# A change to a kernel

A Trainium2 kernel in raw Bass. Each change is traced through the code before it is run; then its result is given, and at the end why.

## The inputs

From the reference program:

~~~python
D_MODEL = 1024
BATCH = 1
SEQ = 1024
DEPTH = 2
N_MIXERS = 4
BLOCK = 128
CONV_K = 4
ROPE_THETA = 10000.0
EPS = 1e-6
LN_EPS = 1e-5
DEEPNORM_ALPHA = (2 * DEPTH) ** 0.25
DEEPNORM_BETA = (8 * DEPTH) ** -0.25
GDN_HEADS = 8
GDN_DK = 128
GDN_DV = 128
GDN_CHUNK = 64
GDN_QK = GDN_HEADS * GDN_DK
GDN_V = GDN_HEADS * GDN_DV
GDN_CONV = 2 * GDN_QK + GDN_V
GDN_IN = GDN_CONV + GDN_V + 2 * GDN_HEADS
SWA_HEADS = 16
SWA_KV_HEADS = 2
SWA_HD = 64
SWA_WINDOW = 128
SWA_Q = SWA_HEADS * SWA_HD
SWA_KV = SWA_KV_HEADS * SWA_HD
SWA_IN = SWA_Q + 2 * SWA_KV + SWA_Q
FOX_HEADS = 16
FOX_HD = 64
FOX_W = FOX_HEADS * FOX_HD
FOX_IN = 4 * FOX_W + FOX_HEADS
MLSTM_HEADS = 8
MLSTM_DQK = 64
MLSTM_DV = 128
MLSTM_CHUNK = 64
MLSTM_QKW = MLSTM_HEADS * MLSTM_DQK
MLSTM_V = MLSTM_HEADS * MLSTM_DV
MLSTM_IN = 2 * MLSTM_QKW + 3 * MLSTM_V + 2 * MLSTM_HEADS
kernel_name = "hybrid_interleaved_gdn_swa_fox_mlstm"
~~~

The reference program's inputs, by name, type and shape:

~~~text
x: float32 [1, 1024, 1024]
a_w_in: float32 [1, 1024, 4112]
a_conv: float32 [1, 4, 3072]
a_a_log: float32 [1, 8]
a_dt_bias: float32 [1, 8]
a_norm_g: float32 [1, 128]
a_w_out: float32 [1, 1024, 1024]
b_w_in: float32 [1, 1024, 2304]
b_sinks: float32 [1, 16]
b_w_out: float32 [1, 1024, 1024]
c_w_in: float32 [0, 1024, 4112]
c_f_bias: float32 [0, 16]
c_q_norm: float32 [0, 64]
c_k_norm: float32 [0, 64]
c_w_out: float32 [0, 1024, 1024]
d_w_in: float32 [0, 1024, 4112]
d_conv: float32 [0, 4, 1024]
d_gate_bias: float32 [0, 16]
d_norm_g: float32 [0, 128]
d_w_out: float32 [0, 1024, 1024]
ln_g: float32 [2, 1024]
ln_b: float32 [2, 1024]
~~~

## The kernel

This version passes the check below. Parts that the changes do not touch are left out, as marked.

~~~python
from contextlib import ExitStack
import numpy as np
import concourse.bass as bass
from concourse import mybir
F32 = mybir.dt.float32
F32R = mybir.dt.float32r
ALU = mybir.AluOpType
ACT = mybir.ActivationFunctionType
P = 128
SEQ = 1024
DM = 1024
NT = SEQ // P
NK = DM // P
HALF = 512
ALPHA = float(4 ** 0.25)
EPS = 1e-6
LN_EPS = 1e-5
NEG = -1e30
GH = 8
CONV_K = 4
QKV_TILES = 3 * GH
TILES = QKV_TILES + GH
GDN_IN = 4112
GATE_COL = 128 * TILES
QKV_GROUPS = 2 * QKV_TILES
SH = 16
HD = 64
KVH = 2
SWA_Z0 = 1280
SCALE = HD ** -0.5
UNITS = SH // 4 * NT
WR = 9
SLICES = 2 * NK
TOKEN_BANKS = (0, 1, 6, 7)
LOGIT_BANKS = ((2, 3), (1, 4))
GATE_BANK, VALUE_BANK, PROB_BANK = 0, 5, 6
PAIRS = UNITS // 2
PASSES = 3
GROUP = NK * PASSES
STEP = 3
AT_ROOTS, AT_SCALE, AT_OUT = 0.1277, 0.1535, 0.215
AT_VALUES = 0.2498
AT_TOKEN = (0.2269, 0.2663)
AT_MATRIX, AT_MATRIX_STEP = 0.2837, 0.0233
AT_BLOCKS, AT_INVERSE, AT_INVERSE_STEP = 0.4843, 0.504, 0.0197
AT_SCAN, AT_SCAN_STEP = 0.5696, 0.0238
LAST_BLOCKS, LAST_INVERSE, LAST_SCAN, LAST_SCAN_STEP = 0.2209, 0.3486, 0.4255, 0.0229
GATE_FROM = 18
GATE_SPLIT = 10
OUT_BANKS = (0, 2, 4, 0, 2, 0, 2, 0)
EARLY = (3, 1)
def slices_before(n, refill):
    if n < 2:
        return (2 * n, 2 * n + 1)
    if n < WR - 2:
        return (n + 2,)
    return range(WR, SLICES) if n == refill else ()
LAG_SCALAR = {"end": 1.7, "piece": 5.5, "A": 1.6, "B": 0.3, "M": 3.0, "T": 0.6, "L": 6.3}
LAG_VECTOR = {"piece": 0.9, "A": 0.1, "C": 0, "M": 0.8, "T": 1.9, "L": 7.5}
def plan(p, lag):
    if p < GH:
        groups = list(range(6 * p, 6 * p + 6))
    elif p == GH:
        groups = list(range(QKV_GROUPS, QKV_GROUPS + GATE_SPLIT))
    elif p == GH + 1:
        groups = list(range(QKV_GROUPS + GATE_SPLIT, 2 * TILES))
    else:
        groups = []
    last = 2 * TILES - 2
    events = []
    for i, g in enumerate(groups):
        t0 = GROUP * i
        for q in range(0, GROUP, STEP):
            events.append((t0 + q, 0, ("mm", g, q)))
        end = t0 + GROUP - 0.5
        events.append((end, 1, ("end", g, 0)))
        if g % 2 == 0 and g // 2 + 1 < TILES:
            events.append((t0 + 6.6, 1, ("weights", g // 2 + 1, 0)))
            if g // 2 + 2 < TILES:
                events.append((t0 + 15.9, 1, ("fetch", g // 2 + 2, 0)))
        if g % 2 == 0 and g // 2 + 1 < TILES:
            events.append((t0 + 6.8, 1, ("low", g // 2 + 1, 0)))
        for k in range(CONV_K if g < QKV_GROUPS else 2):
            if g < last:
                events.append((end + 0.58 + k * 6.95, 2, ("piece", g, k)))
            elif k == 0:
                events.append((end + 0.2, 2, ("piece", g, k)))
    span = GROUP * max(len(groups), 1)
    slots = []
    if 0 <= p - 3 < GH or 0 <= p - 2 < GH:
# ... lines 91 to 93 left out
    if p == GH + 2:
        slots += [(0.1 + 0.2 * k, ("W", k)) for k in range(EARLY[0])]
    if 0 <= p - 2 < GH:
        slots += [(AT_VALUES, ("VS", 0))]
# ... lines 98 to 115 left out
PLANS, SCALAR_PLANS, VECTOR_PLANS = ([plan(p, lag) for p in range(GH + 3)] for lag in ({}, LAG_SCALAR, LAG_VECTOR))
class Link:
    def __init__(self, eng, sem):
        self.eng, self.sem, self.n = eng, sem, 0
    def next(self, ins):
        ins.then_inc(self.sem, 1)
        self.n += 1
    def wait(self):
        self.eng.wait_ge(self.sem, self.n)
def hybrid_trunk(nc, x, a_w_in, a_conv, a_a_log, a_dt_bias, a_norm_g, a_w_out, b_w_in, b_sinks, b_w_out,
# ... lines 126 to 129 left out
    blocks_in = nc.dram_tensor("blocks_in", [2, NT * 4, 32, 32], F32).ap()
    gc_rows = nc.dram_tensor("gc_rows", [16, HALF], F32).ap()
    gc_heads = gc_rows.rearrange("(h a) (c j) -> h (a c) j", a=2, c=4)
    blocks_out = nc.dram_tensor("blocks_out", [2, NT * 4, 32, 32], F32).ap()
    ctx = ExitStack()
    with ctx:
        def sem(name):
            return ctx.enter_context(nc.semaphore(name))
        taken = [0]
        def sbuf(stack, name, shape, dt=F32):
            taken[0] += -(-4 * int(np.prod(shape[1:])) // 32) * 32
            return stack.enter_context(nc.sbuf_tensor(name, shape, dt))
        ps = ctx.enter_context(nc.psum_tensor("ps", [P, 8, HALF], F32))
# ... lines 143 to 149 left out
        def ring_buffers(slots, odd):
            for i in slots:
                qT[i] = sbuf(st, f"qT{i}", [P, SEQ])
                kT[i] = sbuf(st, f"kT{i}", [P, SEQ])
            nT[odd] = sbuf(st, f"nT{odd}", [P, NT, P])
        def chunk_buffers(odd):
            k_dec[odd] = sbuf(st, f"k_dec{odd}", [P, NT, P])
            v_tok[odd] = sbuf(st, f"v_tok{odd}", [P, NT, P])
            aT[odd] = sbuf(st, f"aT{odd}", [P, NT, P])
# ... lines 159 to 323 left out
        s_otev = sem("s_otev")
        L = []
        for i in range(2):
            L.append({n: sem(f"l{i}_{n}") for n in
                      ("ohi", "olo", "wohi", "wolo", "y", "params", "yev", "st", "sqrt", "dve", "ln",
                       "xtr", "xhi", "xlo")})
            L[i]["x"] = [sem(f"l{i}_x{j}") for j in range(2)]
            L[i]["o"] = [sem(f"l{i}_o{j}") for j in range(2)]
            L[i]["wr"] = [sem(f"l{i}_wr{j}") for j in range(2)]
        q_c = sem("q_const")
        q_small = sem("q_small")
        q_kvraw = sem("q_kvraw")
        q_kvhi = sem("q_kvhi")
        q_kvlo = sem("q_kvlo")
        q_slice = sem("q_slice")
        q_raw = [sem(f"q_raw{i}") for i in range(2)]
        q_hi = sem("q_hi")
        q_lo = sem("q_lo")
        q_group = sem("q_group")
        q_rope = sem("q_rope")
        q_dve = sem("q_dve")
        q_tr = sem("q_tr")
        q_tev = sem("q_tev")
        z_rawd = sem("z_rawd")
        z_his = sem("z_his")
        z_los = sem("z_los")
        z_group = sem("z_group")
        z_th = sem("z_th")
        z_t = sem("z_t")
        s_s = sem("s_s")
        s_logit = sem("s_logit")
        s_neg = sem("s_neg")
        s_e = sem("s_e")
        s_norm = sem("s_norm")
        s_pt = sem("s_pt")
        s_pe0 = sem("s_pe0")
        s_pe1 = sem("s_pe1")
        s_pv = sem("s_pv")
        s_ob = sem("s_ob")
        s_bg = sem("s_bg")
        wa_tiles = wa.rearrange("(k p) n -> p k n", p=P)
        wb_tiles = wb.rearrange("(k p) n -> p k n", p=P)
        kv_raw = ws_raw[:, :, :].rearrange("p a (b n) -> p (a b) n", b=2)
        block = ctx.enter_context(nc.Block())
        def bank_free(eng, g):
            if g < 0:
                eng.wait_ge(s_gev, g + 3)
            elif g < QKV_GROUPS:
                eng.wait_ge(s_evac, g + 1)
            else:
                eng.wait_ge(s_zt, g - QKV_GROUPS + 1)
        def channel_tile(w):
            return (w % 3) * GH + w // 3 if w < QKV_TILES else w
        @block.sync
        def _(sp):
            for t in range(NT):
                sp.dma_start(tok[:, t, :], x[0, t * P:(t + 1) * P, :]).then_inc(s_x[t], 16)
            sp.dma_start(bias2[:, 0, :], a_dt_bias[0].partition_broadcast(P)).then_inc(s_small, 16)
            sp.dma_start(bias2[:, 1, :], a_a_log[0].partition_broadcast(P)).then_inc(s_small, 16)
            sp.dma_start(norm_g[:, :], a_norm_g[0].rearrange("(p a) -> p a", a=1)).then_inc(s_small, 16)
            for i, buf in enumerate((qT[0], kT[0], qT[1])):
                sp.dma_start(buf[0:CONV_K, :], a_conv[0][:, DM * i:DM * (i + 1)]).then_inc(s_small, 16)
            sp.wait_ge(s_gr, 2)
            sp.dma_start(gc_rows.rearrange("r (c j) -> (r c) j", c=4), o_tok[0:64, 0, :]).then_inc(s_gio, 16)
            sp.wait_ge(s_gio, 16)
            def gc_broadcast(h):
                sp.dma_start(decay[:, :, :], gc_heads[h].partition_broadcast(P)).then_inc(s_gcb, 16)
# ... lines 391 to 410 left out
            def out_stage(i):
                s = L[i]
                for k in range(NK):
                    if i == 0 and k < 2:
                        sp.wait_ge(s_tr, 2 * GH)
                        sp.wait_ge(s_av, NT * (GH - 1))
                    if i == 1 and k == 0:
                        sp.wait_ge(z_los, NK)
                    if i == 1 and k == 1:
                        sp.wait_ge(z_group, 2 * (NK - 1))
                    if k >= 2:
                        sp.wait_ge(s["wolo"], k - 1)
                    sp.dma_start(wo_raw[:, k % 2, :], w_out[i][k * P:(k + 1) * P, :]).then_inc(s["wr"][k % 2], 16)
                sp.wait_ge(s["olo"], NK)
                sp.dma_start(lng[:, :], ln_g[i].partition_broadcast(P)).then_inc(s["params"], 16)
                sp.dma_start(lnb[:, :], ln_b[i].partition_broadcast(P)).then_inc(s["params"], 16)
                for t in range(NT):
                    if i == 0:
                        if t >= 2:
                            sp.wait_ge(s["yev"], 2 * (t - 1))
                        sp.dma_start(xres[:, t % 2, :], x[0, t * P:(t + 1) * P, :]).then_inc(s["x"][t % 2], 16)
                        if t == 3 or t == NT - 1:
                            b = t // 4
                            if b:
                                sp.wait_ge(q_kvlo, 1)
                            else:
                                sp.wait_ge(s_gated, 2 * GH)
                            sp.dma_start(kv_raw[:, :, :], wb_tiles[:, 4 * b:4 * b + 4, DM:DM + 2 * P])\
                              .then_inc(q_kvraw, 16)
                    else:
                        sp.wait_ge(s["ln"], t + 1)
                        sp.dma_start(out[0, t * P:(t + 1) * P, :], yr[:, t % 2, :]).then_inc(s["o"][t % 2], 16)
# ... lines 443 to 463 left out
        def _(pool):
# ... lines 465 to 477 left out
            def mask_decay(h):
                pool.wait_ge(s_gcb, 16 * (h + 1))
                pool.affine_select(out=decay[:, :, :], in_=decay[:, :, :], compare_op=ALU.is_ge, fill=NEG,
                                   base=0, pattern=[[0, NT], [1, P]], channel_multiplier=-1).then_inc(s_mask, 1)
# ... lines 482 to 509 left out
            def low_gate(j):
                pool.wait_ge(z_his, j + 1)
                if j == 0:
                    pool.wait_ge(q_lo, SLICES)
                if j >= 2:
                    pool.wait_ge(z_group, 2 * (j - 1))
                pool.tensor_tensor(z_lo[j % 2][:, :, :], z_raw[:, :, :], z_hi[j % 2][:, :, :].bitcast(F32),
                                   ALU.subtract).then_inc(z_los, 1)
            def apply_gate(j):
                pool.wait_ge(s_ob, NT // 2 * (j // 2 + 1))
                pool.wait_ge(z_t, 2 * (j + 1))
                pool.tensor_tensor(bT[:, j, :], zg[:, (j + 1) % 3, :], bT[:, j, :], ALU.mult).then_inc(s_bg, 1)
            low_gate(0)
# ... lines 523 to 531 left out
        def _(pe):
            pe.wait_ge(s_const, 6)
            def project(g, q):
# ... lines 535 to 540 left out
                for i in range(q, q + STEP):
                    k, j = i // PASSES, i % PASSES
                    lhs = (w_hi, w_hi, w_lo)[j][w % 2]
                    rhs = (act_hi, act_lo, act_hi)[j]
                    mm = pe.matmul(ps[:, g % 2, :], lhs[:, k, :], rhs[:, k, HALF * b:HALF * (b + 1)],
                                   start=(i == 0), stop=(i == GROUP - 1))
                if q + STEP == GROUP:
                    mm.then_inc(s_group, 1)
            def turn_input(t):
                pe.wait_ge(s_x[t], 16)
                for b in range(2):
                    n = 2 * t + b
                    if n >= 4:
                        pe.wait_ge(s_xlo, n - 3)
                    for k in range(4):
                        mm = pe.transpose(ps[:, 4 + n % 4, k * P:(k + 1) * P],
                                          tok[:, t, (4 * b + k) * P:(4 * b + k + 1) * P], ident[:, :])
                    mm.then_inc(s_xtr, 1)
            for t in range(NT):
                turn_input(t)
            pe.wait_ge(s_xlo, NT)
            for q in range(0, GROUP, STEP):
                project(-2, q)
            pe.wait_ge(s_small, 96)
# ... lines 565 to 569 left out
            pe.wait_ge(s_xlo, 2 * NT)
            for q in range(0, GROUP, STEP):
                project(-1, q)
            pe.wait_ge(s_gev, 2)
            for c in range(NT):
                mm = pe.transpose(ps[:, 3, 16 * c:16 * (c + 1)], gates[:, c * P:(c + 1) * P], ident[0:16, 0:16])
            mm.then_inc(s_gtr, 1)
            for q in range(0, GROUP, STEP):
                project(0, q)
            pe.wait_ge(s_gd, 3)
# ... lines 580 to 621 left out
            def level(h, i):
                n = nT[h % 2]
                if i == 0:
                    pe.wait_ge(s_xr, h + 1)
                    pe.wait_ge(s_m, NT * min(h + 2, GH))
                    if h >= 1:
                        pe.wait_ge(s_otev, 2 * h)
# ... lines 629 to 654 left out
            def with_state(h, c):
                if c == 0:
                    return
                cut = slice(c * P, (c + 1) * P)
                pe.wait_ge(s_state, 7 * h + c)
                pe.wait_ge(s_o, NT * h + c)
                pe.matmul(ps[:, 2, 0:P], kT[h % 3][:, cut], state[:, :], start=True, stop=True).then_inc(s_ks, 1)
                if 7 * h + c - 1 > 0:
                    pe.wait_ge(s_oq, 7 * h + c - 1)
                pe.matmul(ps[:, 3, 0:P], qT[h % 3][:, cut], state[:, :], start=True, stop=True).then_inc(s_qs, 1)
            def solve(h, c):
                if c == 0:
                    pe.wait_ge(s_xl, 2 * h + 2)
                    pe.wait_ge(s_vs, h + 1)
                    rhs = v_tok[h % 2][:, 0, :]
                else:
                    pe.wait_ge(s_resid, 7 * h + c)
                    rhs = resid[:, :]
                if 7 * h + c > 0:
                    pe.wait_ge(s_oq, 7 * h + c)
                pe.matmul(ps[:, 3, P:2 * P], xT[:, c, :], rhs, start=True, stop=True).then_inc(s_y, 1)
            def update(h, c):
                pe.wait_ge(s_vnew, NT * h + c + 1)
                if c == 0 and h >= 1:
                    pe.wait_ge(s_o, NT * h)
                if c < NT - 1:
                    pe.matmul(ps[:, 4, 0:P], k_dec[h % 2][:, c, :], v_new[:, :], start=True, stop=True)\
                      .then_inc(s_su, 1)
                pe.matmul(ps[:, 2, P:2 * P], aT[h % 2][:, c, :], v_new[:, :], start=True, stop=True)\
                  .then_inc(s_av, 1)
            def transpose_out(h):
                pe.wait_ge(s_oscaled, h + 1)
                pe.wait_ge(s_m, NT * min(h + 2, GH))
                for b in range(2):
                    for c in range(4):
                        mm = pe.transpose(ps[:, 5 + b, c * P:(c + 1) * P], o_tok[:, 4 * b + c, :], ident[:, :])
                    mm.then_inc(s_ot, 1)
            def out_step(i, t, k):
                for half in range(2):
                    for j in range(PASSES):
                        lhs = (act_hi, act_hi, act_lo)[j]
                        rhs = (wo_hi, wo_lo, wo_hi)[j][k]
                        mm = pe.matmul(ps[:, OUT_BANKS[t] + half, :], lhs[:, k, t * P:(t + 1) * P],
                                       rhs[:, HALF * half:HALF * (half + 1)],
                                       start=(k == 0 and j == 0), stop=(k == NK - 1 and j == PASSES - 1))
                if k == NK - 1:
                    mm.then_inc(L[i]["y"], 1)
            def out_pair(i, k):
                pe.wait_ge(L[i]["olo"], k + 1)
                pe.wait_ge(L[i]["wolo"], k + 1)
                if i == 0 and k == 0:
                    pe.wait_ge(s_zt, 2 * GH)
                    pe.wait_ge(s_o, NT * GH)
                out_step(i, 0, k)
                out_step(i, 1, k)
            for p, events in enumerate(PLANS):
                for kind, a, b in events:
                    if kind == "mm" and a > 0:
                        project(a, b)
                    elif kind == "W" and a == 0:
                        out_pair(0, 0)
                    elif kind == "T":
                        token_major(p - 1, a)
                    elif kind == "OT":
                        transpose_out(p - 3)
                    elif kind == "M" and a < NT:
                        scores(p - 1, a)
                    elif kind == "L":
                        level(b, a)
                    elif kind == "A":
                        with_state(b, a)
                    elif kind == "B":
                        solve(b, a)
                    elif kind == "C":
                        update(b, a)
            def project_step(n, k):
                bl, t = n // NT, n % NT
                w = (2 * P, HALF, HALF)[bl]
                sl = ((bl - 1) * NK + k) % WR
                hi, lo = (kv_hi[:, k, :], kv_lo[:, k, :]) if bl == 0 else (ws_hi[:, sl, :], ws_lo[:, sl, :])
                if k == 0:
                    if n < 2:
                        pe.wait_ge(L[0]["yev"], 2 * NT)
                        pe.wait_ge(q_kvlo, 2)
                    if bl == 0:
# ... lines 740 to 742 left out
                if bl >= 1 and t == 0:
                    pe.wait_ge(q_lo, (bl - 1) * NK + k + 1)
                for j in range(PASSES):
                    lhs = (act_hi, act_hi, act_lo)[j]
                    rhs = (hi, lo, hi)[j]
                    mm = pe.matmul(ps[:, TOKEN_BANKS[n % 4], 0:w], lhs[:, k, t * P:(t + 1) * P], rhs,
                                   start=(k == 0 and j == 0), stop=(k == NK - 1 and j == PASSES - 1))
                return mm
            def project_tokens(n):
                for k in range(NK):
                    mm = project_step(n, k)
                mm.then_inc(q_group, 1)
            def out_stage(i):
                s = L[i]
                def turn(t):
                    pe.wait_ge(s["ln"], t + 1)
                    for b in range(2):
                        n = 2 * t + b
                        if n >= 4:
                            pe.wait_ge(s["xlo"], n - 3)
                        elif n >= 2:
                            pe.wait_ge(s["yev"], 6)
                        for k in range(4):
                            mm = pe.transpose(ps[:, 4 + (n + 2) % 4, k * P:(k + 1) * P],
                                              tok[:, t, (4 * b + k) * P:(4 * b + k + 1) * P], ident[:, :])
                        mm.then_inc(s["xtr"], 1)
                before = (None, None, None, 0, 1, 3, 4, 5)
                for k in range(1 - i, NK):
                    out_pair(i, k)
                for t in range(2, NT):
                    if before[t] is not None:
                        pe.wait_ge(s["yev"], 2 * (before[t] + 1))
                    for k in range(NK):
                        out_step(i, t, k)
                    if i == 0:
                        for u in ((0,), (1,), (2, 3), (4,), (5,), (6,))[t - 2]:
                            turn(u)
                if i == 0:
                    project_tokens(0)
                    project_tokens(1)
                    turn(NT - 1)
            out_stage(0)
            def turn_tokens(n):
                pe.wait_ge(q_rope, n + 1)
                if n >= 2:
                    pe.wait_ge(q_tev, n - 1)
                for c in range(2 if n < NT else 4):
                    mm = pe.transpose(ps[:, 2 + n % 2, c * P:(c + 1) * P], qr[:, n % 2, c * P:(c + 1) * P], ident[:, :])
                mm.then_inc(q_tr, 1)
# ... lines 792 to 799 left out
                        if k < NK - 1:
                            mm.then_inc(q_slice, 1)
                elif n != last:
                    project_tokens(n)
                turn_tokens(n - 2)
            for n in (3 * NT - 2, 3 * NT - 1):
                turn_tokens(n)
            pe.wait_ge(q_tev, 3 * NT)
            pe.wait_ge(q_c, 6)
            def logits(u):
                jj, n = u // NT, u % NT
                if u >= 2:
                    pe.wait_ge(s_logit, u - 1)
                for i in range(4):
                    r = 64 * (i % 2)
                    mm = pe.matmul(ps[:, LOGIT_BANKS[u % 2][i % 2], 256 * (i // 2):256 * (i // 2 + 1)],
                                   bT[r:r + 64, 2 * jj + i // 2, n * P:(n + 1) * P],
                                   kd[r:r + 64, jj // 2, n * P:(n + 2) * P], start=True, stop=True)
                mm.then_inc(s_s, 1)
            def project_gate(g, third):
                j, b = g // 2, g % 2
                if third == 0:
                    pe.wait_ge(z_los, j + 1)
                    if g:
                        pe.wait_ge(z_t, g)
                for i in range(8 * third, 8 * third + 8):
                    k, q = i // PASSES, i % PASSES
                    lhs = (z_hi, z_hi, z_lo)[q][j % 2]
                    rhs = (act_hi, act_lo, act_hi)[q]
                    mm = pe.matmul(ps[:, GATE_BANK, :], lhs[:, k, :], rhs[:, k, HALF * b:HALF * (b + 1)],
                                   start=(i == 0), stop=(i == GROUP - 1))
                if third == 2:
                    mm.then_inc(z_group, 1)
            def turn_probs(u):
                pe.wait_ge(s_norm, u + 1)
                for w, done in ((0, s_pe0), (1, s_pe1)):
                    if u >= 1:
                        pe.wait_ge(done, u)
                    for i in range(4):
                        mm = pe.transpose(ps[:, PROB_BANK + w, i * P:(i + 1) * P], logit[u % 4][:, i, w * P:(w + 1) * P],
                                          ident[:, :])
                    mm.then_inc(s_pt, 1)
            def values(u):
                jj, n = u // NT, u % NT
                kv = jj // 2
                pe.wait_ge(s_pe0, u + 1)
                pe.wait_ge(s_pe1, u + 1)
                if u >= 2 and u % 2 == 0:
                    pe.wait_ge(s_ob, u // 2)
                at = 256 * (u % 2)
                for e in range(2):
                    for w in range(2):
                        mm = pe.matmul(ps[64 * e:64 * e + 64, VALUE_BANK, at:at + 256].rearrange("p (a q) -> p a q", a=2),
                                       vv[:, n + w, 64 * kv:64 * kv + 64],
                                       prob[:, u % 2, w, e::2, :], start=(w == 0), stop=(w == 1))
                mm.then_inc(s_pv, 1)
            for u in range(4):
                logits(u)
            for k in range(PAIRS):
                project_gate(k, 0)
                turn_probs(2 * k)
                project_gate(k, 1)
                turn_probs(2 * k + 1)
                project_gate(k, 2)
                values(2 * k)
                values(2 * k + 1)
                if k + 2 < PAIRS:
                    logits(2 * k + 4)
                    logits(2 * k + 5)
            out_stage(1)
        @block.scalar
        def _(act):
            own = Link(act, s_act)
            def fetch(w):
                if w >= 0:
                    act.wait_ge(s_wlo, w + 1)
                if w < 0:
                    act.dma_start(w_raw[:, :, 0:16], wa_tiles[:, :, GATE_COL:GDN_IN]).then_inc(s_wraw, 16)
                else:
                    c0 = P * channel_tile(w)
                    act.dma_start(w_raw[:, :, :], wa_tiles[:, :, c0:c0 + P]).then_inc(s_wraw, 16)
            def high(w):
                act.wait_ge(s_wraw, 16 * (w + 2))
                if w >= 1:
                    act.wait_ge(s_group, 2 * w)
                act.activation(w_hi[w % 2][:, :, :], w_raw[:, :, :], ACT.Copy).then_inc(s_whi, 1)
# ... lines 886 to 935 left out
            def gate_tanh(g):
                act.wait_ge(s_tap, g + 1)
                if g:
                    act.wait_ge(s_silu, g)
                act.activation(th[:, :], conv[g % 2], ACT.Tanh).then_inc(s_th, 1)
            def token_major(h, i):
                act.wait_ge(s_tr, 2 * h + i + 1)
                if h >= 2:
                    act.wait_ge(s_av, NT * (h - 1))
                act.activation(v_tok[h % 2][:, 4 * i:4 * i + 4, :],
                               ps[:, 5, :].rearrange("p (c q) -> p c q", c=4), ACT.Copy).then_inc(s_tev, 1)
                for bank, slot, out_sum, done in ((7, 1, "ssk", s_sk), (6, 0, "ssq", s_sq)):
                    if bank == 7:
                        act.wait_ge(s_kd, 2 * h + i + 1)
                    for q in range(4):
                        c = 4 * i + q
                        if NT * h + c:
                            act.wait_ge(done, NT * h + c)
                        act.activation(sq_junk[:, slot, :], ps[:, bank, q * P:(q + 1) * P], ACT.Square,
                                       accum_out=sc[out_sum][:, h, c:c + 1]).then_inc(done, 1)
            def squares(h, c):
                act.wait_ge(s_o, NT * h + c + 1)
                if NT * h + c >= 2:
                    act.wait_ge(s_sso, NT * h + c - 1)
                act.activation(sso_junk[:, c % 2, :], o_tok[:, c, :], ACT.Square, accum_out=sc["sso"][:, h, c:c + 1])\
                   .then_inc(s_sso, 1)
            def high_out(i, k):
                if i == 0:
                    act.wait_ge(s_group, 2 * TILES + 2)
                    act.wait_ge(s_gated, 2 * (k + 1))
                else:
                    act.wait_ge(z_group, 2 * NK)
                    act.wait_ge(s_bg, k + 1)
                act.activation(act_hi[:, k, :], (tok, bT)[i][:, k, :], ACT.Copy).then_inc(L[i]["ohi"], 1)
            def high_wo(i, k):
                act.wait_ge(L[i]["wr"][k % 2], 16 * (k // 2 + 1))
                if k == 1 and i == 0:
                    act.wait_ge(s_av, NT * GH)
                elif k == 1:
                    act.wait_ge(s_pv, UNITS)
                act.activation(wo_hi[k][:, :], wo_raw[:, k % 2, :], ACT.Copy).then_inc(L[i]["wohi"], 1)
            for p, events in enumerate(SCALAR_PLANS):
                h, o = p - 1, p - 3
                for kind, a, b in events:
                    r = b
                    if kind == "W":
                        high_out(0, a)
                        high_wo(0, a)
                    if kind == "end":
                        evacuate(a)
                    elif kind == "piece" and a < QKV_GROUPS and b == CONV_K - 2:
                        gate_tanh(a)
                    elif kind == "weights":
                        high(a)
                    elif kind == "fetch":
                        fetch(a)
                    elif kind == "T":
                        token_major(h, a)
                    elif kind == "OF":
                        if o >= 0:
                            act.wait_ge(s_of, o + 1)
                            act.activation(sc["sso"][:, o, :], sc["sso"][:, o, :], ACT.Sqrt).then_inc(s_fs, 1)
                        if o + 1 < GH:
# ... lines 999 to 1003 left out
                            act.activation(tok[:, o, HALF * q:HALF * (q + 1)], ps[:, 5 + q, :], ACT.Copy)\
                               .then_inc(s_otev, 1)
                    elif kind == "M":
                        if a < NT:
                            if a == 0:
                                act.wait_ge(s_mask, h + 1)
                            act.activation(decay[:, a, :], decay[:, a, :], ACT.Exp, bias=sc["ngc"][:, h, a:a + 1])\
                               .then_inc(s_dt, 1)
                    elif kind == "L" and a == 0:
                        act.wait_ge(s_lv, 4 * r + 1)
                        src = ps[:, 6, 0:256].rearrange("p (c j) -> p c j", c=NT)
                        act.activation(uT[32:64, :, 0:32], src[32:64], ACT.Copy)
                        act.activation(uT[96:128, :, 0:32], src[96:128], ACT.Copy).then_inc(s_ut, 1)
                    elif kind == "L" and a == 2:
                        act.wait_ge(s_lv, 4 * r + 3)
                        act.activation(uT[64:128, :, :], ps[64:128, 6, :].rearrange("p (c j) -> p c j", c=NT),
                                       ACT.Copy).then_inc(s_ut, 1)
                    elif kind == "A" and a >= 1:
                        act.wait_ge(s_qs, 7 * r + a)
                        act.activation(q_state[:, :], ps[:, 3, 0:P], ACT.Copy, scale=sc["exp"][:, r, a:a + 1])\
                           .then_inc(s_oq, 1)
                        squares(r, a - 1)
                    elif kind == "B":
                        act.wait_ge(s_y, NT * r + a + 1)
                        act.activation(v_new[:, :], ps[:, 3, P:2 * P], ACT.Copy, scale=sc["cj"][:, r, a:a + 1])\
                           .then_inc(s_vnew, 1)
                    elif kind == "C" and a == NT - 1:
                        squares(r, a)
            def out_stage(i):
                s = L[i]
                for k in range(NK):
                    if k >= EARLY[i]:
                        high_out(i, k)
                        high_wo(i, k)
                def high_x(t):
                    for b in range(2):
                        n = 2 * t + b
                        act.wait_ge(s["xtr"], n + 1)
                        act.activation(act_hi[:, 4 * b:4 * b + 4, t * P:(t + 1) * P],
                                       ps[:, 4 + (n + 2) % 4, :].rearrange("p (k q) -> p k q", k=4), ACT.Copy)\
                           .then_inc(s["xhi"], 1)
                for t in range(NT):
                    if i == 0 and t in (5, 7):
                        b = t // 2 - 2
                        act.wait_ge(q_kvraw, 16 * (b + 1))
                        act.activation(kv_hi[:, 4 * b:4 * b + 4, :], kv_raw[:, :, :], ACT.Copy).then_inc(q_kvhi, 1)
                    act.wait_ge(s["st"], t + 1)
                    act.activation(mv[:, t % 2, 3:4], mv[:, t % 2, 2:3], ACT.Sqrt).then_inc(s["sqrt"], 1)
                    if i == 0 and t >= 1:
                        high_x(t - 1)
                if i == 0:
                    high_x(NT - 1)
            out_stage(0)
            def high_gate(j):
                act.wait_ge(z_rawd, 16 * (j + 1))
                if j >= 2:
                    act.wait_ge(z_group, 2 * (j - 1))
                act.activation(z_hi[j % 2][:, :, :], z_raw[:, :, :], ACT.Copy).then_inc(z_his, 1)
            def high_slice(n):
                act.wait_ge(q_raw[n % 2], 16 * (n // 2 + 1))
                if n >= WR:
                    act.wait_ge(q_slice, n - WR + 1)
                act.activation(ws_hi[:, n % WR, :], ws_raw[:, n % 2, :], ACT.Copy).then_inc(q_hi, 1)
            for n in range(3 * NT):
# ... lines 1068 to 1072 left out
                act.wait_ge(q_tr, n + 1)
                if bl == 0:
                    act.activation(kd[:, :, (t + 1) * P:(t + 2) * P],
                                   ps[:, 2 + n % 2, 0:256].rearrange("p (a q) -> p a q", a=2), ACT.Copy)\
                       .then_inc(q_tev, 1)
                else:
                    act.activation(bT[:, 4 * (bl - 1):4 * bl, t * P:(t + 1) * P],
                                   ps[:, 2 + n % 2, :].rearrange("p (a q) -> p a q", a=4), ACT.Copy)\
                       .then_inc(q_tev, 1)
            def exponentials(u):
                act.wait_ge(s_neg, u + 1)
                if u >= 2:
                    act.wait_ge(s_norm, u - 1)
                for i in range(4):
                    act.activation(logit[u % 4][:, i, :], logit[u % 4][:, i, :], ACT.Exp,
                                   bias=sm["neg"][:, u % 2, i:i + 1], accum_out=sm["sum"][:, u % 2, i:i + 1])
                act.activation(sm["sink"][:, u % 2, :], sm["off"][:, u % 2, :], ACT.Exp).then_inc(s_e, 1)
            def probs(u):
                for w, done in ((0, s_pe0), (1, s_pe1)):
                    act.wait_ge(s_pt, 2 * u + w + 1)
                    if u >= 2:
                        act.wait_ge(s_pv, u - 1)
                    act.activation(prob[:, u % 2, w], ps[:, PROB_BANK + w, :].rearrange("p (i q) -> p i q", i=4), ACT.Copy)\
                       .then_inc(done, 1)
            exponentials(0)
            exponentials(1)
            for k in range(PAIRS):
                if k % 2 == 0 and k // 2 + 1 < NK:
                    high_gate(k // 2 + 1)
                if k + 1 < PAIRS:
                    exponentials(2 * k + 2)
                probs(2 * k)
                if k + 1 < PAIRS:
                    exponentials(2 * k + 3)
                probs(2 * k + 1)
                act.wait_ge(z_group, k + 1)
                if k:
                    act.wait_ge(z_t, k)
                act.activation(zt[:, :], ps[:, GATE_BANK, :], ACT.Tanh, scale=0.5).then_inc(z_th, 1)
            high_out(1, 0)
            act.wait_ge(s_pt, 2 * (UNITS - 2))
            high_wo(1, 0)
            out_stage(1)
        @block.vector
        def _(dve):
            own = Link(dve, s_dve)
            def low(w):
                dve.wait_ge(s_whi, w + 2)
                dve.tensor_tensor(w_lo[w % 2][:, :, :], w_raw[:, :, :], w_hi[w % 2][:, :, :].bitcast(F32),
                                  ALU.subtract).then_inc(s_wlo, 1)
            low(-1)
            for n in range(2 * NT):
                dve.wait_ge(s_xhi, n + 1)
                t, b = n // 2, n % 2
                cut = (slice(None), slice(4 * b, 4 * b + 4), slice(t * P, (t + 1) * P))
                dve.tensor_tensor(act_lo[cut], ps[:, 4 + n % 4, :].rearrange("p (k q) -> p k q", k=4),
                                  act_hi[cut].bitcast(F32), ALU.subtract).then_inc(s_xlo, 1)
            low(0)
            dve.wait_ge(s_ctr, 1)
            dve.tensor_scalar(convw[:, :, :], ps[:, 2, 0:CONV_K * QKV_TILES].rearrange("p (w k) -> p k w", k=CONV_K),
                              0.5, None, ALU.mult).then_inc(s_cw, 1)
            own.next(dve.tensor_scalar(norm_g[:, :], norm_g[:, :], 0.5, None, ALU.mult))
            dve.wait_ge(s_gtr, 1)
            lg = ps[:, 3, 0:P].rearrange("p (c j) -> p j c", c=NT)
            own.next(dve.tensor_tensor(gt[:, 1], lg[:, GH:2 * GH, :],
                                       bias2[:, 0, :].unsqueeze(2).broadcast_to([P, GH, NT]), ALU.add))
            dve.tensor_scalar(gt[:, 0], lg[:, 0:GH, :], -1.0, 80.0, ALU.mult, ALU.min).then_inc(s_gd, 1)
            own.wait()
            own.next(dve.tensor_scalar(gt[:, 2], gt[:, 1], -1.0, None, ALU.mult))
            own.wait()
            dve.tensor_tensor(gt[:, 3], gt[:, 1], gt[:, 2], ALU.min).then_inc(s_gd, 1)
            dve.wait_ge(s_ga, 3)
            own.next(dve.scalar_tensor_tensor(gt[:, 2], gt[:, 1], 0.0, gt[:, 6], ALU.max, ALU.add))
# ... lines 1146 to 1210 left out
            def scalars(h):
                dve.wait_ge(s_sk, NT * (h + 1))
                dve.tensor_scalar(sc["rk"][:, h, :], sc["ssk"][:, h, :], EPS, None, ALU.add).then_inc(s_ak, 1)
                dve.wait_ge(s_ak, h + 1)
                own.next(dve.tensor_scalar(sc["ssk"][:, h, :], sc["ssk"][:, h, :], EPS, None, ALU.add))
                own.wait()
                own.next(dve.reciprocal(sc["ssk"][:, h, :], sc["ssk"][:, h, :]))
                own.wait()
                own.next(dve.tensor_tensor(sc["cj"][:, h, :], sc["ssk"][:, h, :], sc["beta"][:, h, :], ALU.mult))
                own.wait()
                own.next(dve.tensor_scalar(sc["ncj"][:, h, :], sc["cj"][:, h, :], -1.0, None, ALU.mult))
            def matrices(h, c):
                dve.wait_ge(s_dt, NT * h + c + 1)
                dve.wait_ge(s_kk, NT * h + c + 1)
                bank = 5 + c % 3
                if c == 0:
                    own.wait()
                own.next(dve.scalar_tensor_tensor(nT[h % 2][:, c, :], ps[:, bank, 0:P], sc["ncj"][:, h, c:c + 1],
                                                  decay[:, c, :], ALU.mult, ALU.mult))
                dve.tensor_tensor(aT[h % 2][:, c, :], ps[:, bank, P:2 * P], decay[:, c, :], ALU.mult)\
                   .then_inc(s_m, 1)
            def low_out(i, k):
                dve.wait_ge(L[i]["ohi"], k + 1)
                dve.tensor_tensor(act_lo[:, k, :], (tok, bT)[i][:, k, :], act_hi[:, k, :].bitcast(F32), ALU.subtract)\
                   .then_inc(L[i]["olo"], 1)
            def low_wo(i, k):
                dve.wait_ge(L[i]["wohi"], k + 1)
                if k >= NK - 2:
                    dve.wait_ge((s_gated, s_bg)[i], (2 * GH, NK)[i])
                dve.tensor_tensor(wo_lo[k][:, :], wo_raw[:, k % 2, :], wo_hi[k][:, :].bitcast(F32), ALU.subtract)\
                   .then_inc(L[i]["wolo"], 1)
            for p, events in enumerate(VECTOR_PLANS):
                h, o = p - 1, p - 3
                for kind, a, b in events:
                    r = b
                    if kind == "W":
                        low_out(0, a)
                        low_wo(0, a)
                    if kind == "piece":
                        piece(a, b)
# ... lines 1251 to 1300 left out
                        dve.tensor_copy(xr[32:64, :, 0:32], src[32:64]).then_inc(s_xl, 1)
                    elif kind == "L" and a == 3:
                        dve.wait_ge(s_lv, 4 * r + 4)
                        dve.tensor_copy(xT[0:64, :, 64:128], ps[0:64, 7, :].rearrange("p (c j) -> p c j", c=NT))\
                           .then_inc(s_xl, 1)
                    elif kind == "A" and a >= 1:
                        dve.wait_ge(s_ks, 7 * r + a)
                        if a == 1:
                            dve.wait_ge(s_vs, r + 1)
                        dve.scalar_tensor_tensor(resid[:, :], ps[:, 2, 0:P], sc["nexp"][:, r, a:a + 1],
                                                 v_tok[r % 2][:, a, :], ALU.mult, ALU.add).then_inc(s_resid, 1)
                    elif kind == "C":
                        if a < NT - 1:
                            dve.wait_ge(s_su, 7 * r + a + 1)
                            if a == 0:
                                dve.tensor_copy(state[:, :], ps[:, 4, 0:P]).then_inc(s_state, 1)
                            else:
                                dve.wait_ge(s_state, 7 * r + a)
                                dve.scalar_tensor_tensor(state[:, :], state[:, :], sc["elast"][:, r, a:a + 1],
                                                         ps[:, 4, 0:P], ALU.mult, ALU.add).then_inc(s_state, 1)
                        dve.wait_ge(s_av, NT * r + a + 1)
                        if a == 0:
                            dve.tensor_copy(o_tok[:, 0, :], ps[:, 2, P:2 * P]).then_inc(s_o, 1)
                        else:
                            dve.wait_ge(s_oq, 7 * r + a)
                            dve.tensor_tensor(o_tok[:, a, :], ps[:, 2, P:2 * P], q_state[:, :], ALU.add)\
                               .then_inc(s_o, 1)
            def out_stage(i):
                s = L[i]
                own = Link(dve, s["dve"])
                for k in range(NK):
                    if k >= EARLY[i]:
                        low_out(i, k)
                        low_wo(i, k)
                def low_x(t):
                    for b in range(2):
                        n = 2 * t + b
                        dve.wait_ge(s["xhi"], n + 1)
                        cut = (slice(None), slice(4 * b, 4 * b + 4), slice(t * P, (t + 1) * P))
                        dve.tensor_tensor(act_lo[cut], ps[:, 4 + (n + 2) % 4, :].rearrange("p (k q) -> p k q", k=4),
                                          act_hi[cut].bitcast(F32), ALU.subtract).then_inc(s["xlo"], 1)
                dve.wait_ge(s["params"], 32)
                for t in range(NT):
                    if i == 0 and t in (5, 7):
                        b = t // 2 - 2
                        dve.wait_ge(q_kvhi, b + 1)
                        dve.wait_ge(s["wolo"], NK)
                        dve.tensor_tensor(kv_lo[:, 4 * b:4 * b + 4, :], kv_raw[:, :, :],
                                          kv_hi[:, 4 * b:4 * b + 4, :].bitcast(F32), ALU.subtract).then_inc(q_kvlo, 1)
                    q = t % 2
                    dve.wait_ge(s["y"], t + 1)
                    if i == 0:
                        dve.wait_ge(s["x"][q], 16 * (t // 2 + 1))
                    elif t >= 2:
                        dve.wait_ge(s["o"][q], 16 * (t // 2))
                    if t:
                        dve.wait_ge(s["ln"], t)
                    x_old = xres[:, q, :] if i == 0 else tok[:, t, :]
                    for half in range(2):
                        cut = slice(HALF * half, HALF * (half + 1))
                        dve.scalar_tensor_tensor(yr[:, q, cut], x_old[:, cut], ALPHA, ps[:, OUT_BANKS[t] + half, :],
                                                 ALU.mult, ALU.add).then_inc(s["yev"], 1)
                    for half in range(2):
                        dve.wait_ge(s["yev"], 2 * t + half + 1)
                        own.next(dve.bn_stats(stats[:, q, half, :], yr[:, q, HALF * half:HALF * (half + 1)]))
                    own.wait()
                    own.next(dve.bn_aggr(mv[:, q, 0:2], stats[:, q, :, :].rearrange("p a b -> p (a b)")))
                    own.wait()
                    dve.tensor_scalar(mv[:, q, 2:3], mv[:, q, 1:2], LN_EPS, None, ALU.add).then_inc(s["st"], 1)
                    dve.wait_ge(s["sqrt"], t + 1)
                    own.next(dve.reciprocal(mv[:, q, 3:4], mv[:, q, 3:4]))
                    own.wait()
                    own.next(dve.tensor_scalar(yr[:, q, :], yr[:, q, :], mv[:, q, 0:1], mv[:, q, 3:4],
                                               ALU.subtract, ALU.mult))
                    own.wait()
                    own.next(dve.tensor_tensor(yr[:, q, :], yr[:, q, :], lng[:, :], ALU.mult))
                    own.wait()
                    dst = tok[:, t, :] if i == 0 else yr[:, q, :]
                    dve.tensor_tensor(dst, yr[:, q, :], lnb[:, :], ALU.add).then_inc(s["ln"], 1)
                    if i == 0 and t >= 1:
                        low_x(t - 1)
                if i == 0:
                    low_x(NT - 1)
            out_stage(0)
            own = Link(dve, q_dve)
            def low_slice(n):
                dve.wait_ge(q_hi, n + 1)
                dve.tensor_tensor(ws_lo[:, n % WR, :], ws_raw[:, n % 2, :], ws_hi[:, n % WR, :].bitcast(F32),
                                  ALU.subtract).then_inc(q_lo, 1)
# ... lines 1390 to 1422 left out
            def biased(u):
                jj, n, q = u // NT, u % NT, u % 2
                dve.wait_ge(s_s, u + 1)
                if u >= 4:
                    dve.wait_ge(s_pt, 2 * (u - 3))
                if u >= 2:
                    dve.wait_ge(s_neg, u - 1)
                for i in range(4):
                    head = 4 * jj + i
                    ins = dve.tensor_tensor_reduce(logit[u % 4][:, i, :],
                                                   ps[:, LOGIT_BANKS[q][i % 2], 256 * (i // 2):256 * (i // 2 + 1)],
                                                   window[:, min(n, 1), :], SCALE, sinks[:, head:head + 1],
                                                   ALU.add, ALU.max, sm["max"][:, q, i:i + 1])
                    if i == 3:
                        ins.then_inc(s_logit, 1)
                    else:
                        own.next(ins)
                own.wait()
                dve.wait_ge(s_logit, u + 1)
                if u >= 2:
                    dve.wait_ge(s_e, u - 1)
                own.next(dve.tensor_scalar(sm["neg"][:, q, :], sm["max"][:, q, :], -1.0, None, ALU.mult))
                dve.tensor_tensor(sm["off"][:, q, :], sinks[:, 4 * jj:4 * jj + 4], sm["max"][:, q, :],
                                  ALU.subtract).then_inc(s_neg, 1)
            def normalized(u):
                q = u % 2
                dve.wait_ge(s_e, u + 1)
                if u >= 2:
                    dve.wait_ge(s_norm, u - 1)
                own.next(dve.tensor_tensor(sm["den"][:, q, :], sm["sum"][:, q, :], sm["sink"][:, q, :], ALU.add))
                own.wait()
                own.next(dve.reciprocal(sm["rden"][:, q, :], sm["den"][:, q, :]))
                own.wait()
                for i in range(4):
                    ins = dve.tensor_scalar(logit[u % 4][:, i, :], logit[u % 4][:, i, :], sm["rden"][:, q, i:i + 1], None,
                                            ALU.mult)
                    if i == 3:
                        ins.then_inc(s_norm, 1)
                    else:
                        own.next(ins)
            def branch(k):
                jj, n = 2 * k // NT, 2 * k % NT
                dve.wait_ge(s_pv, 2 * k + 2)
                dve.tensor_scalar(bT[:, 2 * jj:2 * jj + 2, n * P:(n + 2) * P].rearrange("p a (u q) -> p a u q", u=2),
                                  ps[:, VALUE_BANK, :].rearrange("p (u a q) -> p a u q", u=2, a=2), 0.5, None,
                                  ALU.mult).then_inc(s_ob, 1)
            def gate(g):
                j, b = g // 2, g % 2
                dve.wait_ge(z_th, g + 1)
                if j >= 3:
                    dve.wait_ge(s_bg, j - 2)
                dve.scalar_tensor_tensor(zg[:, (j + 1) % 3, HALF * b:HALF * (b + 1)], zt[:, :], 1.0, ps[:, GATE_BANK, :],
                                         ALU.add, ALU.mult).then_inc(z_t, 1)
            biased(0)
            biased(1)
            normalized(0)
            normalized(1)
            for k in range(PAIRS):
                if k + 1 < PAIRS:
                    biased(2 * k + 2)
                    biased(2 * k + 3)
                    normalized(2 * k + 2)
                gate(k)
                if k + 1 < PAIRS:
                    normalized(2 * k + 3)
                branch(k)
            low_out(1, 0)
            dve.wait_ge(s_pt, 2 * (UNITS - 2))
            low_wo(1, 0)
            out_stage(1)
_INS = ["x", "a_w_in", "a_conv", "a_a_log", "a_dt_bias", "a_norm_g", "a_w_out", "b_w_in", "b_sinks", "b_w_out",
        "ln_g", "ln_b"]
def rope_tables():
    half = HD // 2
    inv = np.float32(10000.0) ** (-np.arange(half, dtype=np.float32) / np.float32(half))
    ang = np.arange(SEQ, dtype=np.float32)[:, None] * inv[None, :]
    cos, sin = np.cos(ang), np.sin(ang)
    return (np.concatenate([cos, cos], axis=1).astype(np.float32),
            np.concatenate([-sin, sin], axis=1).astype(np.float32))
def kernel(**inputs):
    import concourse.bacc as _bacc
    from concourse.bass_utils import run_bass_kernel_spmd as _run
    nc = _bacc.Bacc("TRN2", target_bir_lowering=False, num_devices=1)
    cos, sin = rope_tables()
    named = [(n, np.ascontiguousarray(inputs[n])) for n in _INS] + [("rope_cos", cos), ("rope_sin", sin)]
    arrays, args = {}, []
    for name, a in named:
        arrays[f"in_{name}"] = a
        args.append(nc.dram_tensor(f"in_{name}", a.shape, mybir.dt.from_np(a.dtype), kind="ExternalInput").ap())
    args.append(nc.dram_tensor("out_0", (1, SEQ, DM), F32, kind="ExternalOutput").ap())
    hybrid_trunk(nc, *args)
    r = _run(nc, [arrays], core_ids=[0])
    return r.results[0]["out_0"]
~~~

## The check

Each version is built for the chip and then run in the instruction-level simulator with its race detector on. The run must end, and the outputs must be finite and agree with the reference within bounds. A version can fail by a data race, a semaphore race, a deadlock, NaN or inf, wrong values, a read of memory that it has not written, or a refusal by the build. The simulator fills memory that was never written with NaN and refuses most reads of bytes that still belong to an earlier tile.

## Change 1, to the kernel above

~~~diff
--- before.py
+++ after.py
@@ -352,6 +352,7 @@
         z_t = sem("z_t")
         s_s = sem("s_s")
         s_logit = sem("s_logit")
+        z_slice = sem("z_slice")
         s_neg = sem("s_neg")
         s_e = sem("s_e")
         s_norm = sem("s_norm")
@@ -828,8 +829,10 @@
                     rhs = (act_hi, act_lo, act_hi)[q]
                     mm = pe.matmul(ps[:, GATE_BANK, :], lhs[:, k, :], rhs[:, k, HALF * b:HALF * (b + 1)],
                                    start=(i == 0), stop=(i == GROUP - 1))
-                if third == 2:
-                    mm.then_inc(z_group, 1)
+                    if i == GROUP - 1:
+                        mm.then_inc(z_group, 1)
+                    elif g == PAIRS - 1 and q == PASSES - 1:
+                        mm.then_inc(z_slice, 1)
             def turn_probs(u):
                 pe.wait_ge(s_norm, u + 1)
                 for w, done in ((0, s_pe0), (1, s_pe1)):
@@ -964,7 +967,9 @@
                     act.wait_ge(s_group, 2 * TILES + 2)
                     act.wait_ge(s_gated, 2 * (k + 1))
                 else:
-                    act.wait_ge(z_group, 2 * NK)
+                    act.wait_ge(z_slice, min(k + 1, NK - 1))
+                    if k == NK - 1:
+                        act.wait_ge(z_group, 2 * NK)
                     act.wait_ge(s_bg, k + 1)
                 act.activation(act_hi[:, k, :], (tok, bT)[i][:, k, :], ACT.Copy).then_inc(L[i]["ohi"], 1)
             def high_wo(i, k):
@@ -1101,17 +1106,19 @@
                     high_gate(k // 2 + 1)
                 if k + 1 < PAIRS:
                     exponentials(2 * k + 2)
+                else:
+                    act.wait_ge(s_pt, 2 * (UNITS - 2))
+                    high_wo(1, 0)
                 probs(2 * k)
                 if k + 1 < PAIRS:
                     exponentials(2 * k + 3)
+                else:
+                    high_out(1, 0)
                 probs(2 * k + 1)
                 act.wait_ge(z_group, k + 1)
                 if k:
                     act.wait_ge(z_t, k)
                 act.activation(zt[:, :], ps[:, GATE_BANK, :], ACT.Tanh, scale=0.5).then_inc(z_th, 1)
-            high_out(1, 0)
-            act.wait_ge(s_pt, 2 * (UNITS - 2))
-            high_wo(1, 0)
             out_stage(1)
         @block.vector
         def _(dve):
@@ -1482,13 +1489,14 @@
                     biased(2 * k + 2)
                     biased(2 * k + 3)
                     normalized(2 * k + 2)
+                else:
+                    dve.wait_ge(s_pt, 2 * (UNITS - 2))
+                    low_wo(1, 0)
+                    low_out(1, 0)
                 gate(k)
                 if k + 1 < PAIRS:
                     normalized(2 * k + 3)
                 branch(k)
-            low_out(1, 0)
-            dve.wait_ge(s_pt, 2 * (UNITS - 2))
-            low_wo(1, 0)
             out_stage(1)
 _INS = ["x", "a_w_in", "a_conv", "a_a_log", "a_dt_bias", "a_norm_g", "a_w_out", "b_w_in", "b_sinks", "b_w_out",
         "ln_g", "ln_b"]
~~~

### Trace

1. The hunks, in order.
   - Hunk 1 adds the semaphore `z_slice`.
   - Hunk 2, on the tensor engine in `project_gate`, puts `z_group` on the `i == GROUP - 1` matmul. It also adds a `z_slice` increment on the q=2 matmuls of group 15.
   - Hunk 3, in `high_out` for stage 1, replaces the wait on `z_group` 16 by `z_slice` min(k+1, 7), plus `z_group` 16 at k=7. It guards `act_hi[:, k, :]`.
   - Hunk 4, on the scalar engine, moves `high_wo(1, 0)` ahead of `probs(30)` and `high_out(1, 0)` ahead of `probs(31)`. It touches `wo_raw[:, 0]`, `wo_hi[0]`, `bT[:, 0]` and `act_hi[:, 0]`.
   - Hunk 5, on the vector engine, moves `low_wo(1, 0)` and then `low_out(1, 0)` ahead of `gate(15)`. It touches `wo_lo[0]` and `act_lo[:, 0]`.

2. Constants. UNITS = 16 // 4 * 8 = 32, PAIRS = 16, GROUP = 24. The last trip is k=15 and holds group 15, with j=7 and b=1.

3. `z_group` counts. Third 0 covers i=0..7, third 1 covers 8..15, third 2 covers 16..23. The line `if i == GROUP - 1` is true only at i=23, once per group and on the same matmul that the old `if third == 2` reached. Group 0 gives 1, group 7 gives 8, group 15 gives 16. The consumers at 2*(NK-1)=14 and at k+1 are unaffected.

4. `z_slice` counts. In group 15, q=2 falls at i=2, 5, 8, 11, 14, 17, 20 and 23. The last takes the first branch, so seven increments remain, for slices 0..6. `min(k + 1, NK - 1)` asks 1, 2, ..., 7, 7, and the eighth slice also asks `z_group` 16. No wait exceeds its supply. All increments come from one engine, whose matmuls complete in program order by the Trainium skill's TensorE page, so a value n means that the first n slices are finished.

5. Does `z_slice` 1 really free slice 0? Within k=0 the rhs sequence is `(act_hi, act_lo, act_hi)`, read at i=0, 1 and 2. Group 14 read the b=0 half earlier in the same queue, and group 15 reads the b=1 half. Other reads by gate groups of slice 0 precede these. After i=2 no read of `act_hi[:, 0]` or `act_lo[:, 0]` remains until `out_pair(1, 0)`. That call waits on `L[1]["olo"]` 1. Overwriting slice 0 while i=3..23 reads slices 1..7 is disjoint along the free dimension.

6. `act_lo[:, 0, :]` is written by `low_out(1, 0)`, which begins with `dve.wait_ge(L[i]["ohi"], k + 1)`. That increment follows the `z_slice` wait, and the i=1 read of `act_lo` precedes i=2. Closed by the `ohi` wait.

7. Source `bT[:, 0, :]`. `act.wait_ge(s_bg, k + 1)` asks 1, from `apply_gate(0)`, which waited for `s_ob` 4 and `z_t` 2. Is anything still writing it? `branch(15)` has jj = 30 // 8 = 3 and writes bT tiles 6 and 7. The pool's later multiplies write tiles j ≥ 1. Logits for jj=0 (units 0..7) read tiles 0 and 1 long before. Tile 0 is stable.

8. Stage 1 slices k ≥ 1 run in `out_stage(1)`, after the scalar engine has passed `act.wait_ge(z_group, k + 1)` with 16. For them the weaker `z_slice` wait loosens nothing on that queue; only slice 0 gains.

9. `wo_raw[:, 0]`. The sync queue loads k=0 after `z_los` 8, and `high_wo(1, 0)` waits for `wr[0]` 16. The k=2 load into the same slot waits for `wolo` 1, posted by `low_wo(1, 0)`, which itself waited for `wohi` 1. Both readers of slot 0 are done before the refill, and only one DMA on `wr[0]` can be in flight at the wait for 16. Slot 1 still waits for `z_group` 14, then for `wolo` 2 at k=3. Moving the split earlier lets the k=2 load begin sooner.

10. `wo_hi[0]` and `wo_lo[0]`. Their allocation lies in left-out lines, so what they overlay is not printed. Which accesses now come later than these writes? Transposes of units 30 and 31 read `logit[2]` and `logit[3]`, values read `prob` and `vv`, group 15 reads `z_hi[1]` and `z_lo[1]`, and `gate(15)` uses `zt` and `zg`. The wait on `s_pt` 2*(32-2)=60 covers transposes through unit 29, the last users of `logit[0]` and `logit[1]`. Each of those is [P, 4, 256] fp32, 4096 bytes, the size of one [P, 1024] weight tile. Index 1 carries its own wait `s_pv` UNITS, which fits an overlay on `prob`. Both moved calls keep the 60 wait in front of them. The printed lines therefore fit an overlay on the two retired logit buffers and show none on a live one.

11. Would earlier writers of `logit[0]` and `logit[1]` be ordered? `exponentials(28)` and `(29)` lead to `s_e`, then to `normalized`, then to `s_norm`, then to the transposes counted in `s_pt`. The chain covers writers and readers on both new writing engines.

12. Deadlock, scalar engine at k=15. `s_pt` 60 needs `turn_probs(29)` in the tensor engine's trip 14, which needs `s_norm` 30 and `s_pe0` 29, from `probs(28)` in scalar trip 14. `wr[0]` needs `z_los` 8, from the pool after `high_gate(7)` at scalar k=12. `probs(30)` needs `turn_probs(30)`: `s_norm` 31 from vector trip 14, `s_pe0` 30 from `probs(29)`, and `project_gate(15, 0)` before it with `z_t` 15 from `gate(14)`. None depends on vector trip 15.

13. `high_out(1, 0)` waits for `z_slice` 1, posted in third 0 before `turn_probs(30)`, and for `s_bg` 1. `probs(31)` then needs `turn_probs(31)`, which needs `s_pe0` 31 from `probs(30)`, already issued. It also needs `s_pv` 30, from trip 14's `values(29)`. Nothing waits backwards.

14. Vector engine at k=15. `low_wo(1, 0)` needs `wohi` 1 and `low_out(1, 0)` needs `ohi` 1, both satisfied by step 13 without vector work. `gate(15)` needs `z_th` 16, after `z_group` 16, and `s_bg` 5, from `apply_gate(4)` with `s_ob` 12 and `z_t` 10. `branch(15)` needs `s_pv` 32; `values(30)` needs `s_ob` 15 from `branch(14)`. The tensor engine meets no wait on vector trip 15 until `out_stage(1)`. No cycle.

15. Operands and PSUM. The moved operations are the same copies and subtractions on SBUF tiles, so no new bank pairing arises. Instruction counts on `ohi`, `wohi`, `olo` and `wolo` stay one per k, since `EARLY[1]` = 1 still skips k=0 in the stage. One more semaphore is a small growth against the 256 that the Trainium skill gives per core, of which some are reserved.

16. Weighing. The riskiest new access of visible memory is the overwrite of `act_hi[:, 0, :]` during group 15, closed by `act.wait_ge(z_slice, min(k + 1, NK - 1))`. The remaining uncertainty is the unseen overlay of `wo_hi[0]` and `wo_lo[0]`, for which the retained `s_pt` 60 is the fitting guard. No fault follows from the printed lines; the forecast is a pass.

Verdict before the run: it passes the check (chance of passing: 86 in 100).

### Result

The version failed with a data race.

~~~text
PsumBankConflict: PSUM bank conflict (core 0): Activation READ(ps) and the earlier PE WRITE(ps) both use PSUM bank 0, partitions 0-31, and nothing orders them: the earlier instruction is PE instruction #4814 and engine Activation is only synchronized with PE instructions through #4803.
Prior Instruction I-7401 :  PE Matmult out=[dt.float32@ps_set:[[4096, 128], [1, 512]]] in=[dt.float32r@wo_hi0_set:[[1024, 128], [1, 512]], dt.float32r@act_lo_set:[[8192, 128], [1, 128]]] start_tensor_calc=False stop_tensor_calc=False tile_size=(128, 128) tile_position=(0, 0) 
Current Instruction I-10120 : ACT Activation wait:S[z_t]>=15 out=[dt.float32@zt_set:[[512, 128], [1, 512]]] in=[dt.float32@ps_set:[[4096, 128], [1, 512]], 0, 0.5, 0] func=ActivationFunctionType.Tanh  update:S[z_th]++1
  F
~~~

## Trying a fix

The message sets the Tanh of scalar trip 15, with `z_t` 15, against an unordered earlier PE write to bank 0. That matmul takes `wo_hi0` and `act_lo`: it is `out_step(1, 0, 0)`, and `OUT_BANKS[0]` equals `GATE_BANK`. `out_pair(1, 0)` waits only for `olo` 1 and `wolo` 1. Before the change, the vector engine posted both after `gate(15)`, hence after `z_th` 16. Its moved calls `low_wo(1, 0)` and `low_out(1, 0)` now post them earlier, so PE can overwrite group 15 before Tanh and `gate(15)` read it. PE has to wait for `z_t` 16, which follows both reads. One wait in `out_pair` keeps the early splits. Banks 1 to 4 are covered by `s_norm` 32; bank 5 is first written after `olo` 8, which follows `branch(15)`.

~~~diff
--- before.py
+++ after.py
@@ -707,4 +707,6 @@
                     pe.wait_ge(s_zt, 2 * GH)
                     pe.wait_ge(s_o, NT * GH)
+                if i == 1 and k == 0:
+                    pe.wait_ge(z_t, 2 * NK)
                 out_step(i, 0, k)
                 out_step(i, 1, k)
~~~

`z_t` 16 is posted by `gate(15)`, which waits for the last Tanh through `z_th` 16, so both bank 0 readers finish before the first output matmul. The count is exact: sixteen gates, one increment each. No cycle arises, since Tanh and `gate(15)` need only earlier PE work. The remaining risk is a fault hidden behind this one, likely in the left-out overlays of the output weights; the early splits themselves had already been issued without complaint. Chance of passing: 92 in 100.

The patched version passed the check.

The run confirms that waiting for `z_t` 16 orders both bank 0 readers before the first output matmul, and that no second fault shows in the check; the patched version was not run on a chip. The wait cures the fault. The early splits of slice 0 stay; given up is any overlap of the first output pair with the last Tanh and `gate(15)`. What `wo_hi[0]` and `wo_lo[0]` overlay lies in left-out lines, so that part of the early splits rests on the passed check and not on printed code.

## Why change 1 failed

The deciding rule is on the Trainium skill's PSUM page: accesses of two engines to one bank and quadrant must be ordered. Before the change, the position of `low_out(1, 0)` behind `gate(15)` on the vector queue supplied that order through `olo` 1; no wait in `out_pair` named the gate bank. A chip can be harmed too (not run). An overlap raises `PSUM_COLLISION` with wrong reads, and the j=0 matmul with `start` true overwrites gate values not yet read.

The trace in hindsight. Step 15 went wrong: "so no new bank pairing arises". It looked at the operands of the moved copies and subtractions, which lie in SBUF, and not at what their increments release. Step 5 had already named the consumer, `out_pair(1, 0)` waiting on `L[1]["olo"]` 1, and step 14 said that the tensor engine meets no wait on vector trip 15 "until `out_stage(1)`". Neither step asked whether a wait there covers `gate(15)` before the first output matmul. In `out_pair(1, 0)` none does; `olo` 2, which does follow `gate(15)`, is asked only in `out_pair(1, 1)`.

The printed lines `GATE_BANK, VALUE_BANK, PROB_BANK = 0, 5, 6`, `OUT_BANKS = (0, 2, 4, 0, 2, 0, 2, 0)` and the reads of `ps[:, GATE_BANK, :]` by the Tanh and by `gate` show the conflict. Step 16 then ranked the `act_hi` overwrite as the riskiest access, although step 5 had closed it soundly. Its sentence "No fault follows from the printed lines" is false for the same reason as step 15. The recounted semaphore values in steps 3, 4, 12, 13 and 14 hold.

To carry over. When a semaphore increment moves earlier past other work on its queue, list what that work read or wrote and check that each waiter's own conflicting accesses are still ordered after it. For PSUM, compare the bank constants.
